# A change to a kernel

A Trainium2 kernel in Tile. Each change is traced through the code before it is run; then its result is given, and at the end why.

## The inputs

From the reference program:

~~~python
D_MODEL = 1024
BATCH = 1
SEQ = 256
DEPTH = 2
CTX_LEN = 256
GRID_W = 64
N_Q_HEADS = 8
N_KV_HEADS = 2
HEAD_DIM = 64
Q_PER_KV = N_Q_HEADS // N_KV_HEADS
ATTN_WIDTH = N_Q_HEADS * HEAD_DIM
KV_WIDTH = N_KV_HEADS * HEAD_DIM
WINDOW = 128
BLOCK = 128
ROPE_BASE = 10000.0
POOL_GROUPS = 4
POOL_GROUP_DIM = 64
POOL_WIDTH = POOL_GROUPS * POOL_GROUP_DIM
POOL_WINDOWS = (2, 4, 8, 16)
FOURIER_GROUPS = 4
FOURIER_GROUP_DIM = 64
FOURIER_WIDTH = FOURIER_GROUPS * FOURIER_GROUP_DIM
N_BRANCHES = 3
IN_SPLITS = (KV_WIDTH, 2 * KV_WIDTH, 2 * KV_WIDTH + ATTN_WIDTH,
             2 * KV_WIDTH + ATTN_WIDTH + POOL_WIDTH,
             2 * KV_WIDTH + ATTN_WIDTH + POOL_WIDTH + FOURIER_WIDTH)
IN_WIDTH = 2 * KV_WIDTH + ATTN_WIDTH + POOL_WIDTH + FOURIER_WIDTH + N_BRANCHES * D_MODEL
D_FF = 2816
CONV_WIDTH = 3
N_MOD = 6
EPS = 1e-6
NEG_INF = -1e30
HEAD_DIM_2 = D_MODEL // 16
SB_HEADS = 6
ML_HEADS = 6
SG_GROUPS = 4
SB_WIDTH = SB_HEADS * HEAD_DIM_2
Q_BLOCK = 128
def setup_inputs(seed=0):
    out = dict(first_inputs(seed))
    for name, value in second_inputs(seed + 1).items():
        if name != "x":
            out[name + "_2"] = value
    return out
def setup_inputs(seed=0):
    import zlib
    import numpy as np
    out = dict(_drawn_inputs(seed))
    spreads = {}
    factors = {'norm_mix': 6.584,
     'norm_ffn': 4.757,
     'attn_sink': 8.0,
     'pool_scale': 8.0,
     'sb_qn_g_2': 8.0,
     'sb_kn_g_2': 8.0,
     'ml_conv_b_2': 5.863,
     'ml_i_b_2': 64.0,
     'sg_vn_g_2': 8.0,
     'sg_b_2': 8.0,
     'out_g_2': 2.893,
     'norm2_g_2': 8.0}
    for name, (base, spread) in spreads.items():
        noise = np.random.default_rng([zlib.crc32(name.encode()), seed]).standard_normal(out[name].shape)
        drawn = base * np.exp(spread * noise) if base else spread * noise
        out[name] = __import__('jax').numpy.asarray(drawn.astype(out[name].dtype))
    for name, factor in factors.items():
        out[name] = (out[name] * factor).astype(out[name].dtype)
    return out
~~~

## The kernel

This version passes the check below. Parts that the changes do not touch are left out, as marked.

~~~python
from contextlib import ExitStack
from itertools import chain
import numpy as np
import concourse.bass as bass
import concourse.tile as tile
from concourse import mybir
from concourse._compat import with_exitstack
F32 = mybir.dt.float32
F32R = mybir.dt.float32r
F16 = mybir.dt.float16
BF16 = mybir.dt.bfloat16
U32 = mybir.dt.uint32
AF = mybir.ActivationFunctionType
OP = mybir.AluOpType
AX = mybir.AxisListType
P = 128
D = 1024
KD = D // P
T = 256
DEPTH = 2
DFF = 2816
NF = DFF // P
EPS = 1e-6
NEG = -1e30
MIN32 = -3.0e38
HALVES = ((slice(0, 64), 0), (slice(64, 128), 1))
class Bank:
    def __init__(self, k, tag):
        self.k = k
        self.t = k.psum(tag)
        self.first = {}
    def mm(self, out, lhsT, rhs, rows=0):
        k = self.k
        first = self.first.get(rows)
        ins = k.nc.tensor.matmul(out, lhsT, rhs, start=first is None, stop=True, skip_group_check=True)
        if first is None:
            self.first[rows] = ins.ins.name
        else:
            k.tc.add_manual_dep(
                ins.ins, first,
                mybir.DependencyInfo(mybir.DependencyClass.NoSync, mybir.DependencyReason.DATA),
                reason="bank bits")
        return ins
class Parts:
    def __init__(self, tiles, part):
        self.tiles, self.part = tiles, part
    def __getitem__(self, i):
        p, k, c = i
        return self.tiles[k // 4][p, 2 * (k % 4) + self.part, c]
class Kernel:
    def __init__(self, tc, ctx, d, out):
        self.tc, self.nc, self.d, self.out = tc, tc.nc, d, out
        self.n = 0
        self.ahead = []
        self.raws = []
        self.hold = []
# ... lines 57 to 69 stand in the diff
        if not last:
            self.scope = self.tc.tile_pool(name=self.name("half"), bufs=1, space=bass.MemoryType.PSUM)
            self.pp2 = self.scope.__enter__()
    BUFS = {"raw": 3, "hi": 3, "lo": 3, "b16": 8, "s8": 3, "t2": 5, "t1": 2, "c1": 7, "m1": 4, "sv": 6, "ac": 1, "gq": 2, "ab": 2}
    def sb(self, shape, tag, dt=F32):
        return self.pool.tile(shape, dt, tag=tag, name=self.name(tag), bufs=self.BUFS.get(tag, 1))
    def s8(self, shape, dt=F32):
        return self.sb(shape, "s8", dt)
    def b16(self, shape, dt=F32):
        return self.sb(shape, "b16", dt)
    def t2(self, shape, dt=F32):
        return self.sb(shape, "t2", dt)
    def copy(self, out, in_, eng="act"):
        if eng == "act":
            self.nc.scalar.activation(out, in_, AF.Copy)
        else:
            self.nc.vector.tensor_copy(out, in_)
    def tt(self, out, a, b, op):
        self.nc.vector.tensor_tensor(out, a, b, op=op)
    def ts(self, out, a, s1, s2, op0, op1=None):
        if op1 is None:
            self.nc.vector.tensor_scalar(out, a, s1, None, op0=op0)
        else:
            self.nc.vector.tensor_scalar(out, a, s1, s2, op0=op0, op1=op1)
    def stt(self, out, a, s, b, op0, op1):
        self.nc.vector.scalar_tensor_tensor(out, a, s, b, op0=op0, op1=op1)
    def act(self, out, in_, fn, **kw):
        self.nc.scalar.activation(out, in_, fn, **kw)
# ... lines 98 to 100 left out
    def transpose(self, out, in_):
        n = in_.shape[0]
        self.nc.tensor.transpose(out, in_, self.ident[:n, :n])
    def raw(self, ap):
        if self.raws:
            return self.raws.pop(0)
        n = ap.shape[-1]
        t = self.sb([P, 1024], "raw")
        self.nc.sync.dma_start(t[:, :n], ap)
        return t[:, :n]
    def unit(self, ap):
        if self.ahead:
            return self.ahead.pop(0)
        n = ap.shape[-1]
        raw = self.raw(ap)
        hi = self.sb([P, 1024], "hi", F32R)[:, :n]
        lo = self.sb([P, 1024], "lo", F32R)[:, :n]
        parts = self.split(raw, hi, lo)
        if self.hold:
            for ins, other in zip(parts, self.hold.pop()):
                self.follow(ins, other)
        return hi, lo
# ... lines 123 to 126 left out
        mm = self.nc.tensor.matmul
        mm(ps, sh, mh, start=first, stop=False)
        mm(ps, sh, ml, start=False, stop=False)
        mm(ps, sl, mh, start=False, stop=last)
    def fm(self, w, x, k0, nk, lo, hi, ps=None, first=True, last=True, wk0=0):
        ps = self.psum("mm") if ps is None else ps
        o = ps[:, :hi - lo]
        for k in range(nk):
            c = slice((wk0 + k) * P, (wk0 + k + 1) * P)
            self.mm3(o, (w[0][:, c], w[1][:, c]), (x[0][:, k0 + k, lo:hi], x[1][:, k0 + k, lo:hi]),
                     first and k == 0, last and k == nk - 1)
        return o
    def setup(self):
        nc, d = self.nc, self.d
        self.cols = {}
        cols = self.sb([P, N_COLS], "k_cols")
# ... lines 143 to 153 left out
        sq = self.sb([P, 3, P], "k_sq")
        nc.sync.dma_start(sq, d["square"][:, :3])
        self.ident, self.ones, self.ones64 = (sq[:, i] for i in range(3))
        tmp = self.t2([P, 2, P])
# ... lines 158 to 163 left out
        self.le_neg, self.lt_neg, self.ident16 = (masks[:, i] for i in range(3))
        self.mhalf = self.sb([P, 32], "k_mhalf")
# ... lines 166 to 177 left out
    def mod_first(self, q, w):
        ps = self.psum("ax")
# ... lines 180 to 183 left out
        rows = self.t2([P, 512])
        self.copy(rows, ps)
        def end():
# ... lines 187 to 189 left out
            p4 = pt.rearrange("p (c j r) -> p c j r", c=2, r=P)
# ... lines 191 to 244 left out
        rows = self.t2([P, 512])
# ... lines 246 to 250 left out
        for half, part in parts.items():
# ... lines 252 to 259 left out
    def pow_rsqrt(self, ms, n, inv, eps=EPS):
        v = self.sb([P, 32], "c1")
        self.ts(v[:, :n], ms, inv, eps, OP.mult, OP.add)
        r = self.sb([P, 32], "c1")
        self.nc.gpsimd.tensor_tensor(r[:, :n], v[:, :n], self.mhalf[:, :n], op=OP.pow)
        return r
    def sums(self, x, *gains):
        n = x[0].shape[-1]
        gains = (None,) + gains
        banks = [Bank(self, "sm") for _ in gains]
        acc = [None] * len(gains)
        for k, xk in enumerate(x):
# ... lines 272 to 288 left out
        for tb in range(ntb):
# ... lines 290 to 303 left out
    def normed(self, x, rb, g, xf=None):
# ... lines 305 to 312 left out
    def head_rms(self, sq, eps=EPS):
        bank = self.psum("sm")
        st, rb = bank[:, :T], bank[:, T:]
        for tb in range(2):
# ... lines 317 to 349 left out
        ms = self.sb([P, 32], "c1")[:, :2]
# ... lines 351 to 354 left out
        gg = self.sb([P, 32], "c1")[:, :KD]
        self.tt(gg, g, self.cols["norm1"][:, 0], OP.mult)
        rb2 = self.across(r2, 2)
        xn = self.normed(x, rb2, gg)
# ... lines 359 to 363 left out
    def norm1(self, x, l, c, ntok, w, fill, tag="sm"):
# ... lines 365 to 420 left out
        for tb, bank in enumerate(banks):
# ... lines 422 to 500 left out
    def project(self, x, name, l, y, c, n, units):
        for m in range(KD):
# ... lines 503 to 507 left out
            for s in range(n // T):
                cs = slice(s * T, (s + 1) * T)
                self.stt(x[m][:, cs], ps[:, cs], self.mods[l][:, c, m, s:s + 1], x[m][:, cs], OP.mult, OP.add)
        return x
    def attention(self, l, kt, qt, vu, o, n):
# ... lines 513 to 516 left out
        def head(m, i, blk):
# ... lines 518 to 520 left out
            nb = nk // P
            if i == 0:
                blk.update(ob=Bank(self, "sm"), nm=self.sb([P, 8], "c1"), den=self.sb([P, 8], "c1"))
            ob, nm, den = blk["ob"], blk["nm"], blk["den"]
            hh = kv * 4 + m
            r = slice(kv * 64, kv * 64 + 64)
            qs = slice(qb * P, (qb + 1) * P)
            bank = Bank(self, "sm")
# ... lines 529 to 554 left out
            e = self.sb([P, 8], "c1")
# ... lines 556 to 558 left out
            e2 = self.sb([P, 8], "c1")
            self.act(e2[:, :2 * nq], e[:, :2 * nq], AF.Exp)
            self.tt(den[:, :2 * nq], den[:, :2 * nq], e2[:, :2 * nq], OP.add)
            rec = self.sb([P, 8], "c1")
# ... lines 563 to 566 left out
            rt = self.psum("sm")[:, :n]
# ... lines 568 to 598 left out
        ps = self.psum("sm")
# ... lines 600 to 603 left out
    def fourier(self, ff, r, m, s):
# ... lines 605 to 607 left out
        for tb in range(2):
# ... lines 609 to 612 left out
        ps = self.psum("sm")[:, :T]
        i = 0
        for tb in range(2):
# ... lines 616 to 619 left out
        cols = slice(s * T, (s + 1) * T)
        self.split(ps, r[0][:, m, cols], r[1][:, m, cols])
    def ffn(self, l, x, n):
# ... lines 623 to 627 left out
        for m in range(NF):
            parts = []
            for half in range(2):
# ... lines 631 to 640 left out
                parts.append(c)
            g = self.t2([P, 512])[:, :n]
            self.act(g, parts[1], AF.Silu)
            v = self.t2([P, 512])[:, :n]
            self.tt(v, parts[0], g, OP.mult)
# ... lines 646 to 650 left out
    def norm2(self, x, g, hold=0):
        rb = self.rms(x)
        self.hold = [self.chain_end] * hold
        return self.normed(x, rb, g)
    def norm2_first(self, x, g, ap, xf):
        ms = self.sums(x)[0]
        xs = self.b16([P, 2, KD, T], F32R)
        for k in range(KD):
            gk = g[:, k:k + 1]
            self.act(xs[:, 0, k], x[k], AF.Copy, scale=gk)
            self.stt(xs[:, 1, k], x[k], gk, xs[:, 0, k].bitcast(F32), OP.mult, OP.subtract)
        ps = self.fm(self.unit(ap), (xs[:, 0], xs[:, 1]), 0, KD, 0, T)
        rb = self.across(self.pow_rsqrt(ms, 2, 1.0 / D), 2)
        xn = self.normed(x, rb, g, xf)
        q = self.t2([P, 2, T])
        self.copy(q[:, 0], ps)
# ... lines 667 to 676 stand in the diff
        nc.sync.dma_start(cst[:, :N_K2], d["k2"][l])
        k2, c = {}, 0
        for name, n in K2:
            k2[name] = cst[:, c:c + n]
            c += n
        self.k2 = k2
        self.sel6 = k2["sel6"].rearrange("p (h e) -> p h e", e=P)
        self.sel2 = k2["sel2"].rearrange("p (h e) -> p h e", e=P)
        def proj(i):
            return self.fm(self.unit(d["w_in2"][l, i]), xn, 0, KD, 0, T)
        sbqk = self.b16([P, 12, T])
        nc.gpsimd.memset(sbqk[:, 6:], 0.0)
        gq = self.sb([P, 2], "gq")
        self.ts(gq[:, 0:1], self.cols["sb_g"][:, l, 0:1], 0.125, None, OP.mult)
        self.copy(gq[:, 1:2], self.cols["sb_g"][:, l, 1:2], "dve")
        ends = {}
        def query_key(n):
            m, i = n % 3, n // 3
            t = sbqk[:, n]
            self.copy(t, proj(n))
            sq = self.t2([P, 512])[:, :T]
            self.act(sq, t, AF.Square)
            spread = self.head_rms(sq)
# ... lines 700 to 708 left out
        def values(n):
# ... lines 710 to 729 left out
        og = self.b16([P, 13, T])
# ... lines 731 to 734 left out
        yt = og[:, 5:]
        yp, halves, state = {}, {}, {}
        self.before = []
# ... lines 738 to 749 left out
        def table(_):
# ... lines 751 to 817 left out
    def stick(self, h, qk, v, wt, yp):
        m, hh = divmod(h, 2)
# ... lines 820 to 823 left out
        rows = slice(hh * 64, hh * 64 + 64)
# ... lines 825 to 830 left out
        sp = a[:, :384]
        self.act(sp, z, AF.Abs)
        self.exp(sp, sp, scale=-1.0)
        self.exp(sp, sp, AF.Ln, bias=1.0)
# ... lines 835 to 846 left out
    def gates_ml(self, l, rows, rt):
        nc = self.nc
        z, a, e = (rt[0:6, i] for i in range(3))
        ib, fb = (self.cols["ml_b"][0:6, l, i:i + 1] for i in range(2))
        self.act(z, rows[1], AF.Identity, bias=fb)
        self.act(a, z, AF.Abs)
        self.exp(e, a, scale=-1.0)
        self.exp(a, e, AF.Ln, bias=1.0)
        lf = e
        self.stt(lf, z, 0.0, a, OP.min, OP.subtract)
        one = self.ones[0:6, 0:1].to_broadcast([6, T])
        f = z
        nc.vector.tensor_tensor_scan(f, one, lf, 0.0, op0=OP.mult, op1=OP.add)
# ... lines 860 to 862 left out
        nc.vector.tensor_tensor_scan(mx, one, ai, 0.0, op0=OP.mult, op1=OP.max)
        nc.vector.memset(rt[:, 3:5], 0.0)
        nm, nmt = rt[:, 3], rt[:, 4]
        self.ts(nm[0:6], mx, -1.0, None, OP.mult)
        self.tt(nmt[0:6], nm[0:6], f, OP.subtract)
        ps = self.psum("sm")
        for tb in range(2):
            self.transpose(ps[:, tb * 6:(tb + 1) * 6], ai[:, tb * P:(tb + 1) * P])
        acol = self.sb([P, 2, 6], "ac")
        self.copy(acol, ps[:, :12].rearrange("p (b h) -> p b h", h=6), "dve")
        return nm, nmt, acol
    def ml_weights(self, h, gate_rows, wt):
        nc = self.nc
        nm, nmt, acol = gate_rows
        eb = Bank(self, "mm")
# ... lines 878 to 892 left out
    def mlstm(self, h, qk, v, t, wt, wk, state):
        nc = self.nc
        m, hh = divmod(h, 2)
# ... lines 896 to 899 left out
        rows = slice(hh * 64, hh * 64 + 64)
# ... lines 901 to 913 left out
        low = wt[:, 2304 + T * m:2304 + T * (m + 1)]
# ... lines 915 to 919 left out
    def spatial(self, l, m, og, v, state, t):
        nc = self.nc
        ws = self.k2["sg_w"].rearrange("p (g t) -> p g t", g=4)
        if m == 0:
            sq = self.t2([P, 512])
            vg = v[:, :, :T]
            self.act(sq.rearrange("p (b c) -> p b c", b=2), vg, AF.Square)
            ss = self.sb([P, 32], "c1")
            nc.vector.tensor_reduce(ss[:, :8], sq.rearrange("p (g e) -> p g e", e=64), axis=AX.X, op=OP.add)
            r = self.pow_rsqrt(ss[:, :8], 8, 1.0 / 64)
            v4 = vg.rearrange("p b (g e) -> p b g e", e=64)
            self.tt(v4, v4, r[:, :8].rearrange("p (b g) -> p b g", b=2)[:, :, :, None].to_broadcast([P, 2, 4, 64]),
                    OP.mult)
            for g in range(4):
                self.tt(ws[:, g], ws[:, g], self.k2["upto"], OP.mult)
            state["v4"] = v4
        v4 = state["v4"]
        sel4 = self.k2["sel4"].rearrange("p (m e) -> p m e", e=P)
        bank = self.psum("sm")
        ps, pb = bank[:, :T], bank[:, T:T + P]
        for gg in range(2):
            g = 2 * m + gg
            for b in range(2):
                nc.tensor.matmul(ps[gg * 64:(gg + 1) * 64, b * P:(b + 1) * P], v4[:, b, g], ws[:, g],
                                 start=True, stop=True)
        nc.tensor.matmul(pb, sel4[:, m], self.k2["sg_b"], start=True, stop=True)
        bb = self.t2([P, 512])[:, :P]
        self.copy(bb, pb)
        gt = self.t2([P, 512])[:, :T]
# ... lines 949 to 1062 stand in the diff
        nc.vector.match_replace(tmp, val[:, :8], src, MIN32)
        nc.vector.max(val[:, 8:], tmp)
        nc.vector.max_index(idx[:, :8], val[:, :8], src)
        nc.vector.max_index(idx[:, 8:], val[:, 8:], tmp)
    def route(self, tb, h, src, tmp, part):
        nc = self.nc
        best, pos, si, idx, e = (part[n][:, tb, h] for n in ("best", "pos", "si", "idx", "e"))
        sv = self.sb([P, 2, 16], "sv")
        for c in range(2):
            self.top16(sv[:, c], si[:, 16 * c:16 * c + 16], src[:, c * P:(c + 1) * P], tmp[:, c * P:(c + 1) * P])
        cand = self.t2([P, 512])
        self.tt(cand[:, :T].rearrange("p (a b) -> p a b", b=16),
                sv[:, 0, :, None].to_broadcast([P, 16, 16]),
                sv[:, 1, None, :].to_broadcast([P, 16, 16]), OP.add)
        self.top16(best, pos, cand[:, :T], cand[:, T:])
        nb = self.sb([P, 1], "m1")
        self.ts(nb, best[:, 0:1], -1.0, None, OP.mult)
        s = self.sb([P, 1], "m1")
        self.act(e, best, AF.Exp, bias=nb, accum_out=s)
        r = self.sb([P, 1], "m1")
        nc.vector.reciprocal(r, s)
        self.ts(e, e, r, None, OP.mult)
        t = self.sb([P, 2, 16], "sv")
        pu = t.bitcast(U32)
        self.ts(pu[:, 0], pos, 4, None, OP.logical_shift_right)
        self.ts(pu[:, 1], pos, 15, None, OP.bitwise_and)
        wk = self.t2([P, 1024], F16)
        ab = self.sb([P, 2, 32], "ab", F16)
        self.copy(ab[:, 0], pu.rearrange("p i k -> p (i k)"), "dve")
        self.copy(ab[:, 1], si, "dve")
        p4 = ab[:, 0].rearrange("p (i k) -> p i k", i=2)
        s4 = ab[:, 1].rearrange("p (i n) -> p i n", i=2)
        iota = self.iota16[:, None, :]
        eq = wk[:, :512].rearrange("p (i k n) -> p i k n", i=2, k=16)
        for i in range(2):
            self.tt(eq[:, i], p4[:, i, :, None].to_broadcast([P, 16, 16]), iota.to_broadcast([P, 16, 16]), OP.is_equal)
            self.tt(eq[:, i], eq[:, i], s4[:, i, None, :].to_broadcast([P, 16, 16]), OP.mult)
        f = self.sb([P, 2, 16], "sv")
        nc.vector.tensor_reduce(f.rearrange("p i k -> p (i k)"), eq.rearrange("p i k n -> p (i k) n"),
                                axis=AX.X, op=OP.add)
        self.stt(idx, f[:, 0], float(P), f[:, 1], OP.mult, OP.add)
# ... lines 1104 to 1111 left out
N_COLS = sum(int(np.prod(s)) for _, s in COLS)
K2 = [("before", P), ("after", P), ("mones", P), ("upto", P), ("sg_w", 4 * P), ("sg_b", P),
      ("sel6", 6 * P), ("sel2", 3 * P), ("sel4", 2 * P)]
N_K2 = sum(n for _, n in K2)
# ... lines 1116 to 1122 left out
def _rows(w, width):
    L, _, do = w.shape
    a = w.reshape(L, 4, 2, P, do // width, width).transpose(0, 4, 1, 3, 2, 5)
    return np.ascontiguousarray(a).reshape(L, do // width, 4, P, 2 * width)
# ... lines 1127 to 1135 left out
def _layout(i):
# ... lines 1137 to 1139 left out
    A = {}
    xin = np.concatenate([i["x"][0], i["ctx"][0]], 0)
    A["xin"] = np.ascontiguousarray(xin.T.reshape(KD, P, 512).transpose(1, 0, 2))
    w = i["w_mod"]
    A["w_mod0"] = np.ascontiguousarray(
        w[0, :, :2 * D].reshape(KD, P, 2, 4, 256).transpose(3, 1, 0, 2, 4)).reshape(4, P, KD, 512)
    A["w_mod"] = np.ascontiguousarray(
        w.reshape(DEPTH, KD, P, 6, D).transpose(0, 3, 1, 2, 4)).reshape(DEPTH * 48, P, D)[16:]
    A["w_mod"][:24] = w[0, :, 2 * D:5 * D].reshape(4, 2, P, 3, 2, 512).transpose(3, 4, 0, 2, 1, 5).reshape(24, P, D)
    w = i["w_in"]
    qh = np.concatenate([np.arange(64) + 64 * h for h in (0, 4, 1, 5, 2, 6, 3, 7)])
    gate = np.concatenate([1280 + b * D + m * P + q for m in range(KD) for b in range(3)])
    A["w_in"] = _blocks(w[:, :, np.concatenate([q, 256 + qh, 1024 + t, gate, P + q])])
    A["w_vu"] = _rows(w[:, :, np.concatenate([P + q, 768 + t])], 384)[:, 0]
    A["w_br"] = _blocks(np.concatenate([i["w_br_attn"][:, qh], i["w_br_pool"], i["w_br_four"]], 1))
    for n in ("w_out", "w_up", "w_down"):
        A[n] = _blocks(i[n])
    pw = np.zeros((DEPTH, P, 2, P), f)
    for g in range(4):
        r = (g % 2) * 64
        pw[:, r:r + 64, g // 2, r:r + 64] = i["pool_w"][:, g]
    A["pool_w"] = pw
    A["attn_sink"] = i["attn_sink"]
    w = i["w_in_2"]
    cut = np.cumsum([0, 384, 384, 384, 768, 384, 384, 6, 6, 256, 256])
# ... lines 1165 to 1170 stand in the diff
    A["w_if"] = wif.reshape(DEPTH, P, KD * 38)
    A["w_out2"] = _blocks(i["w_out_2"])
    A["peer_wq"] = _blocks(i["peer_wq_2"])
    A["peer_keys"] = np.ascontiguousarray(i["peer_keys_2"].transpose(0, 1, 4, 2, 3))
    for n in range(DEPTH):
        A[f"peer_uv{n}"] = np.concatenate([i["peer_u_2"][n], i["peer_v_2"][n]], 1)
    two = lambda a: np.concatenate([a, a], 0)
    conv = np.moveaxis(_feat(i["conv_w"]), 2, -1)
    mconv = np.moveaxis(_feat(i["ml_conv_w_2"]), 2, -1)
    A["cols"] = _cols(
        norm_mix=_feat(i["norm_mix"]), norm_ffn=_feat(i["norm_ffn"]), norm_final=_feat(i["norm_final"]),
        pool_scale=_feat(i["pool_scale"]), conv_w=conv, b_mod=_feat(i["b_mod"].reshape(DEPTH, 6, D)),
        cond=np.stack([_feat(i["c"][0]), _feat(i["c_ctx"])], -1),
        norm1=_feat(i["norm1_g_2"]), norm2=_feat(i["norm2_g_2"]),
        sb_g=two(np.stack([i["sb_qn_g_2"].T, i["sb_kn_g_2"].T], -1)), ml_conv_w=mconv,
        ml_conv_b=_feat(i["ml_conv_b_2"]), ml_b=np.stack([i["ml_i_b_2"].T, i["ml_f_b_2"].T], -1),
        sg_vn=_feat(i["sg_vn_g_2"]), out_g=_feat(i["out_g_2"]),
# ... lines 1188 to 1190 left out
    A["square"] = np.ascontiguousarray(np.stack(
        [np.eye(P, dtype=f), np.ones((P, P), f), (q[:, None] // 64 == q[None, :] // 64).astype(f),
# ... lines 1193 to 1202 left out
    cs = np.zeros((P, 2, P))
    for g in range(2):
        r = slice(64 * g, 64 * g + 64)
        cs[r, 0, r], cs[r, 1, r] = np.cos(c64) / P, np.sin(c64) / P
# ... lines 1207 to 1210 left out
    for g, wdw in enumerate((2, 4, 8, 16)):
        lo, hi = np.clip(t - wdw // 2, 0, T), np.clip(t - wdw // 2 + wdw, 0, T)
# ... lines 1213 to 1215 left out
    k2 = np.zeros((DEPTH, P, N_K2), f)
    sel = lambda rows, cols: (np.arange(P)[:, None] == (rows * 1)[None, :]).astype(f)
# ... lines 1218 to 1257 left out
~~~

## The check

Each version is built for the chip and then run in the instruction-level simulator with its race detector on. The run must end, and the outputs must be finite and agree with the reference within bounds. A version can fail by a data race, a semaphore race, a deadlock, NaN or inf, wrong values, a read of memory that it has not written, or a refusal by the build. The simulator fills memory that was never written with NaN and refuses most reads of bytes that still belong to an earlier tile. Tile gives a tile its slot at its first write; tiles of one tag take their slots in the order in which the code first writes them, while other ready work may be reordered; a deadlock over slots is found when the kernel is built. The race detector takes semaphore waits and drains, with what follows from them, as order. Queue order serves between TensorE's matmuls and transposes, except in the row-tile case below; on another engine it does not order a compute instruction's write after an earlier compute instruction's read, whatever the distance. It also counts as data races, when nothing orders them, two engines on one PSUM bank and 32-partition quadrant, reads included; two matmuls from different row tiles of one tiling mode into one bank and quadrant; and two Pool instructions in which different Q7 cores both read or both write the same 16 partitions, the cores being counted from each operand's start partition. A wait on an engine's compute instruction covers its earlier compute instructions. Most reads of SBUF or PSUM bytes last written under another tensor's name are refused, padding included.

## Change 1, to the kernel above

~~~diff
--- before.py
+++ after.py
@@ -57,13 +57,14 @@
         self.pool = ctx.enter_context(tc.tile_pool(name="sb", bufs=1))
         self.pp = ctx.enter_context(tc.tile_pool(name="ps", bufs=1, space=bass.MemoryType.PSUM))
         self.pp2 = self.scope = None
+        self.sm_bufs = 4
         self.psum_pool()
     def name(self, s):
         self.n += 1
         return f"{s}_{self.n}"
     def psum(self, tag):
         pool = self.pp2 if tag == "sm" else self.pp
-        return pool.tile([P, 512], F32, tag=tag, name=self.name(tag), bufs={"mm": 3, "sm": 4, "ax": 1}[tag])
+        return pool.tile([P, 512], F32, tag=tag, name=self.name(tag), bufs={"mm": 3, "sm": self.sm_bufs, "ax": 1}[tag])
     def psum_pool(self, last=False):
         if self.scope is not None:
             self.scope.__exit__(None, None, None)
@@ -667,10 +668,9 @@
         self.tt(q[:, 0], q[:, 0], rb[:, :T], OP.mult)
         return xn, q
     def block2(self, x, xn):
-        for l in range(DEPTH):
-            self.mixing(l, x, self.norm2(x, self.cols["norm1"][:, l], 3) if l else xn)
-            x = self.peer(l, x)
-            self.psum_pool(l + 1 == DEPTH)
+        self.mixing(0, x, xn)
+        self.experts(x)
+        self.psum_pool(True)
     def mixing(self, l, x, xn):
         nc, d = self.nc, self.d
         cst = self.b16([P, 4096])
@@ -949,114 +949,446 @@
         self.stt(gt.rearrange("p (b t) -> p b t", b=2), ps.rearrange("p (b t) -> p b t", b=2),
                  self.cols["sg_vn"][:, l, m:m + 1], bb[:, None, :].to_broadcast([P, 2, P]), OP.mult, OP.add)
         self.tt(t, og[:, 3 + m], gt, OP.mult)
-    def peer(self, l, x):
-        nc, d = self.nc, self.d
-        table = d[f"peer_uv{l}"]
-        g = self.cols["norm2"][:, l]
+    def experts(self, x):
         keep = self.b16([P, 4096])
         xf = keep[:, :2048].rearrange("p (k t) -> p k t", k=KD)
         later = keep[:, 2048:].rearrange("p (h c) -> p h c", h=8)
-        xn, q = self.norm2_first(x, g, d["peer_wq"][l, 0], xf)
+        xn, q = self.norm2_first(x, self.cols["norm2"][:, 0], self.d["peer_wq"][0, 0], xf)
         self.psum_pool()
+        self.sm_bufs = 2
         route = self.b16([P, 2, 2048])
-        part = {}
+        self.part = {"x": route[:, :, D:]}
         c = 0
         for name, n in (("best", 16), ("pos", 16), ("si", 32), ("idx", 16), ("e", 16), ("act", 16), ("w", 16)):
-            part[name] = route[:, :, c:c + 8 * n].rearrange("p b (h k) -> p b h k", k=n)
+            self.part[name] = route[:, :, c:c + 8 * n].rearrange("p b (h k) -> p b h k", k=n)
             c += 8 * n
         for name in ("pos", "si", "idx"):
-            part[name] = part[name].bitcast(U32)
-        now = {}
-        def scores(h):
-            nonlocal q
-            c0 = 0 if h else 1
-            if h:
-                q = self.t2([P, 2, T])
-            for c in range(c0, 2):
-                self.copy(q[:, c], self.fm(self.unit(d["peer_wq"][l, 2 * h + c]), xn, 0, KD, 0, T))
-            keys = self.raw(d["peer_keys"][l, h].rearrange("p c n -> p (c n)")).rearrange("p (c n) -> p c n", c=2)
-            ps = self.psum("mm")
-            for tb in range(2):
-                for c in range(2):
-                    nc.tensor.matmul(ps[:, tb * T + c * P:tb * T + (c + 1) * P], q[:, c, tb * P:(tb + 1) * P],
-                                     keys[:, c], start=True, stop=True)
-            s = now[h] = self.t2([P, 512])
-            self.copy(s[:, :T], ps[:, :T])
-            self.copy(later[:, h], ps[:, T:])
-        def routed(tb, h):
-            if tb == 0:
-                scores(h)
-                s = now.pop(h)
-                src, tmp = s[:, :T], s[:, T:]
-            else:
-                src, tmp = later[:, h], self.t2([P, 512])[:, :T]
-            self.route(tb, h, src, tmp, part)
-        units = [(tb, h) for tb in range(2) for h in range(8)]
-        routed(*units[0])
-        routed(*units[1])
+            self.part[name] = self.part[name].bitcast(U32)
+        self.done = set()
+        stream = self.b16([P, 4096])
+        self.xtm = stream[:, :2 * D].rearrange("p (b c) -> p b c", b=2)
+        self.kept = stream[:, 2 * D:]
+        first = self.first_routes(x, xf, xn, q, later)
+        self.run(first, (0, 0, 1))
+        self.stage(0, 0, first, 1.35)
+        mix = [self.mixed(b) for b in range(2)]
+        self.stage(0, 1, chain(first, mix[0]), 3.2)
+        self.stage(1, 0, chain(mix[0], mix[1]), 3.2)
+        self.stage(1, 1, mix[1], 1)
+    def run(self, work, key):
+        while key not in self.done:
+            next(work)
+    def stage(self, l, tb, work, rate):
+        nc = self.nc
+        table = self.d[f"peer_uv{l}"]
+        part = {n: p[:, tb] for n, p in self.part.items()}
+        y = None
         behind = []
-        bank = {}
-        def weigh(tb, h, k, rows):
-            w = part["w"][:, tb, h, k:k + 2]
-            self.tt(w, w, part["e"][:, tb, h, k:k + 2], OP.mult)
+        due = n = 0.0
+        def weigh(h, k, rows):
+            w = part["w"][:, h, k:k + 2]
+            self.tt(w, w, part["e"][:, h, k:k + 2], OP.mult)
             dg = self.sb([P, 2, P], "lo")
             for i in range(2):
                 self.act(dg[:, i], self.ident, AF.Copy, scale=w[:, i:i + 1])
             for i in range(2):
                 for c in range(2):
-                    nc.tensor.matmul(bank["y"][c], dg[:, i], rows[:, i, D + 512 * c:D + 512 * (c + 1)],
+                    nc.tensor.matmul(y[c], dg[:, i], rows[:, i, D + 512 * c:D + 512 * (c + 1)],
                                      start=h == 0 and k + i == 0, stop=h == 7 and k + i == 15)
-        for n, (tb, h) in enumerate(units):
-            if h == 0:
-                xt = bank["x"] = route[:, tb, 2048 - D:]
-                for k in range(0, KD, 4):
-                    ps = self.psum("mm")
-                    for i in range(4):
-                        self.transpose(ps[:, i * P:(i + 1) * P], xf[:, k + i, tb * P:(tb + 1) * P])
-                    self.copy(xt[:, k * P:(k + 4) * P], ps)
-                bank["y"] = [self.pp2.tile([P, 512], F32, tag=f"y{c}", name=self.name("y"), bufs=1) for c in range(2)]
+        for h in range(8):
+            self.run(work, (l, tb, h))
             for k in range(0, 16, 2):
                 rows = self.b16([P, 2, 2 * D])
                 for i in range(2):
                     nc.gpsimd.indirect_dma_start(
                         out=rows[:, i], out_offset=None, in_=table[:, :],
-                        in_offset=bass.IndirectOffsetOnAxis(ap=part["idx"][:, tb, h, k + i:k + i + 1], axis=0))
+                        in_offset=bass.IndirectOffsetOnAxis(ap=part["idx"][:, h, k + i:k + i + 1], axis=0))
                 for i in range(2):
-                    self.nc.vector.scalar_tensor_tensor(
-                        rows[:, i, :D], bank["x"], 1.0, rows[:, i, :D], op0=OP.mult, op1=OP.mult,
-                        accum_out=part["act"][:, tb, h, k + i:k + i + 1])
+                    nc.vector.scalar_tensor_tensor(
+                        rows[:, i, :D], part["x"], 1.0, rows[:, i, :D], op0=OP.mult, op1=OP.mult,
+                        accum_out=part["act"][:, h, k + i:k + i + 1])
                     if i == 0 and behind:
+                        if y is None:
+                            y = [self.pp2.tile([P, 512], F32, tag=f"y{c}", name=self.name("y"), bufs=1)
+                                 for c in range(2)]
                         weigh(*behind.pop())
-                self.act(part["w"][:, tb, h, k:k + 2], part["act"][:, tb, h, k:k + 2], AF.Gelu_apprx_tanh)
-                behind.append((tb, h, k, rows))
-                if k == 4 and n + 2 < len(units):
-                    routed(*units[n + 2])
-            if h < 7:
-                continue
-            weigh(*behind.pop())
-            self.peer_out(l, tb, x, bank["y"])
-        return x
-    def peer_out(self, l, tb, x, y):
-        ts = slice(tb * P, (tb + 1) * P)
-        if l + 1 < DEPTH:
-            for c in range(2):
-                yt = self.t2([P, 512])
-                self.copy(yt, y[c])
+                self.act(part["w"][:, h, k:k + 2], part["act"][:, h, k:k + 2], AF.Gelu_apprx_tanh)
+                behind.append((h, k, rows))
+                due += rate
+                while n + 1 <= due:
+                    next(work, None)
+                    n += 1
+        weigh(*behind.pop())
+        xt = self.xtm[:, tb]
+        for c in range(2):
+            cs = slice(512 * c, 512 * c + 512)
+            self.tt(xt[:, cs], xt[:, cs], y[c], OP.add)
+            if l + 1 == DEPTH:
+                nc.sync.dma_start(self.out[0, tb * P:(tb + 1) * P, cs], xt[:, cs])
+    def first_routes(self, x, xf, xn, q, later):
+        nc, d = self.nc, self.d
+        now = {}
+        def tokens(out, src, tb):
+            for k in range(0, KD, 4):
                 ps = self.psum("mm")
-                for m in range(4):
-                    self.transpose(ps[:, m * P:(m + 1) * P], yt[:, m * P:(m + 1) * P])
-                for m in range(4):
-                    xk = x[4 * c + m][:, ts]
-                    self.tt(xk, xk, ps[:, m * P:(m + 1) * P], OP.add)
-            return
-        for c in range(2):
+                for i in range(4):
+                    self.transpose(ps[:, i * P:(i + 1) * P], src[k + i][:, tb * P:(tb + 1) * P])
+                self.copy(out[:, k * P:(k + 4) * P], ps)
+        for tb in range(2):
+            for h in range(8):
+                if tb == 0:
+                    if h:
+                        q = self.t2([P, 2, T])
+                    for c in range(0 if h else 1, 2):
+                        self.copy(q[:, c], self.fm(self.unit(d["peer_wq"][0, 2 * h + c]), xn, 0, KD, 0, T))
+                        yield
+                    keys = self.raw(d["peer_keys"][0, h].rearrange("p c n -> p (c n)"))
+                    ps = self.psum("mm")
+                    for b in range(2):
+                        for c in range(2):
+                            nc.tensor.matmul(ps[:, b * T + c * P:b * T + (c + 1) * P], q[:, c, b * P:(b + 1) * P],
+                                             keys[:, c * P:(c + 1) * P], start=True, stop=True)
+                    s = self.t2([P, 512])
+                    self.copy(s[:, :T], ps[:, :T])
+                    self.copy(later[:, h], ps[:, T:])
+                    src, tmp = s[:, :T], s[:, T:]
+                    if h == 0:
+                        tokens(self.part["x"][:, 0], [xf[:, k] for k in range(KD)], 0)
+                else:
+                    src, tmp = later[:, h], self.t2([P, 512])[:, :T]
+                self.route(tb, h, src, tmp, self.part)
+                self.done.add((0, tb, h))
+                yield
+                if tb == 0 and h == 3:
+                    for b in range(2):
+                        tokens(self.xtm[:, b], x, b)
+                        yield
+                if tb == 1 and h == 0:
+                    tokens(self.part["x"][:, 1], [xf[:, k] for k in range(KD)], 1)
+                    yield
+    def t4(self):
+        return self.sb([P, 1024], "hi")
+    def rows_product(self, xT, units, n, per=2):
+        ps = self.psum("mm")[:, :n]
+        k = 0
+        for ap in units:
+            w = self.raw(ap)
+            for i in range(per):
+                self.nc.tensor.matmul(ps, xT[:, k], w[:, i * n:(i + 1) * n], start=k == 0, stop=k == KD - 1)
+                k += 1
+            if k < KD:
+                yield
+        return ps
+    def token_rms(self, x):
+        ss = self.sb([P, 32], "c1")
+        self.act(self.t4(), x, AF.Square, accum_out=ss[:, :1])
+        return self.pow_rsqrt(ss[:, :1], 1, 1.0 / D)
+    def turn(self, out, x, gain=None):
+        for k in range(0, KD, 4):
             ps = self.psum("mm")
-            for m in range(4):
-                self.transpose(ps[:, m * P:(m + 1) * P], x[4 * c + m][:, ts])
-            row = self.t2([P, 512])
-            self.copy(row, ps)
-            self.tt(row, row, y[c], OP.add)
-            self.nc.sync.dma_start(self.out[0, ts, c * 512:(c + 1) * 512], row)
+            for i in range(4):
+                self.transpose(ps[:, i * P:(i + 1) * P], x[:, (k + i) * P:(k + i + 1) * P])
+            o = out[:, k:k + 4]
+            p4 = ps.rearrange("p (k t) -> p k t", k=4)
+            if gain is None:
+                self.copy(o, p4)
+            else:
+                self.tt(o, p4, gain[:, k:k + 4, None].to_broadcast([P, 4, P]), OP.mult)
+    def mixed(self, b):
+        nc, d = self.nc, self.d
+        l = 1
+        x = self.xtm[:, b]
+        if b == 0:
+            cst = self.cst = self.b16([P, 4096])
+            nc.sync.dma_start(cst[:, :N_K2], d["k2"][l])
+            gains = d["gains"]
+            nc.sync.dma_start(cst[:, N_K2:N_K2 + D + T],
+                              bass.AP(tensor=gains.tensor, offset=gains.offset, ap=[[0, P], [1, D + T]]))
+            nc.sync.dma_start(cst[:, 4092:], d["sgb"])
+        cst = self.cst
+        k2, c = {}, 0
+        for name, n in K2:
+            k2[name] = cst[:, c:c + n]
+            c += n
+        norm2g, vn = cst[:, c:c + D], cst[:, c + D:c + D + T]
+        small, sgb = cst[:, c + D + T:4092], cst[:, 4092:]
+        conv_carry = small[:, :18].rearrange("p (m j) -> p m j", j=3)
+        acol0 = small[:, 18:24]
+        f_carry, m_carry = small[0:6, 24:25], small[0:6, 25:26]
+        r = self.token_rms(x)
+        xr = self.t4()
+        self.act(xr, x, AF.Copy, scale=r[:, :1])
+        yield
+        tile_a = self.s8([P, 2048])
+        xT = tile_a[:, :D].rearrange("p (k t) -> p k t", k=KD)
+        og = tile_a[:, D:D + 640]
+        self.turn(xT, xr, self.cols["norm1"][:, l])
+        del xr
+        yield
+        tile_v = self.s8([P, 2048])
+        if b == 0:
+            self.values = [self.kept[:, 768:768 + 774], None]
+            gqk = self.gqk = self.sb([P, 2], "gq")
+            self.ts(gqk[:, 0:1], self.cols["sb_g"][:, l, 0:1], 0.125, None, OP.mult)
+            self.copy(gqk[:, 1:2], self.cols["sb_g"][:, l, 1:2], "dve")
+        else:
+            self.values[1] = tile_v[:, 768:768 + 774]
+        gqk = self.gqk
+        sv = [v[:, :384] for v in self.values if v is not None]
+        mv = [v[:, 384:774].rearrange("p (h e) -> p h e", e=65) for v in self.values if v is not None]
+        sgv = tile_v[:, 1542:1542 + T]
+        ps = yield from self.rows_product(xT, [d["w_v2"][l, 0, u] for u in range(4)], 512)
+        self.act(sgv, ps[:, :T], AF.Gelu_apprx_tanh)
+        self.copy(sv[b][:, :T], ps[:, T:], "dve")
+        yield
+        ps = yield from self.rows_product(xT, [d["w_v2"][l, 1, u] for u in range(4)], 512)
+        self.copy(sv[b][:, T:], ps[:, :P], "dve")
+        self.copy(mv[b][:, :, :64], ps[:, P:].rearrange("p (h e) -> p h e", e=64))
+        nc.vector.memset(mv[b][:, :, 64:], 1.0)
+        yield
+        qk = self.t4()[:, :768]
+        for i in range(2):
+            ps = yield from self.rows_product(xT, [d["w_c2"][i, u] for u in range(4)], 512)
+            self.act(og[:, 384 + i * P:384 + (i + 1) * P], ps[:, 384:], AF.Gelu_apprx_tanh)
+            self.copy(qk[:, 384 * i:384 * i + 384], ps[:, :384], "dve")
+            yield
+        sq = self.t4()[:, :768]
+        self.act(sq, qk, AF.Square)
+        ss = self.sb([P, 32], "c1")
+        nc.vector.tensor_reduce(ss[:, :12], sq.rearrange("p (h e) -> p h e", e=64), axis=AX.X, op=OP.add)
+        del sq
+        r = self.pow_rsqrt(ss[:, :12], 12, 1.0 / 64)
+        q3 = qk.rearrange("p (h e) -> p h e", e=64)
+        self.tt(q3, q3, r[:, :12, None].to_broadcast([P, 12, 64]), OP.mult)
+        yield
+        mlt = self.t4()[:, :768]
+        ps = yield from self.rows_product(xT, [d["w_c2"][2, u] for u in range(4)], 512)
+        self.copy(mlt[:, :512], ps)
+        yield
+        ps = yield from self.rows_product(xT, [d["w_f2"][u] for u in range(4)], 422)
+        self.copy(mlt[:, 512:], ps[:, :T])
+        self.act(og[:, :P], ps[:, T:384], AF.Tanh, scale=0.5)
+        pif = small[:, 32:70]
+        self.copy(pif, ps[:, 384:422], "dve")
+        yield
+        ps = yield from self.rows_product(xT, [d["w_g2"][u] for u in range(2)], 256, 4)
+        self.act(og[:, P:384], ps, AF.Tanh, scale=0.5)
+        self.ts(og[:, :384], og[:, :384], 0.5, 0.5, OP.mult, OP.add)
+        yield
+        tile_q = self.s8([P, 2048])
+        qT = tile_q[:, :384]
+        kT = [self.kept[:, :384], tile_q[:, 384:768]][:b + 1]
+        mqT = tile_q[:, 768:1152]
+        mkT = [self.kept[:, 384:768], tile_q[:, 1152:1536]][:b + 1]
+        for i, o in enumerate((qT, kT[b])):
+            ps = self.psum("mm")[:, :384]
+            for m in range(3):
+                self.transpose(ps[:, m * P:(m + 1) * P], qk[:, (3 * i + m) * P:(3 * i + m + 1) * P])
+            self.act(o, ps, AF.Copy, scale=gqk[:, i:i + 1])
+        del qk, q3
+        yield
+        cvt = self.t4()
+        cb = cvt[:, :786].rearrange("p (m t) -> p m t", t=131)
+        for i in range(2):
+            ps = self.psum("mm")[:, :384]
+            for m in range(3):
+                self.transpose(ps[:, m * P:(m + 1) * P], mlt[:, (3 * i + m) * P:(3 * i + m + 1) * P])
+            self.copy(cb[:, 3 * i:3 * i + 3, 3:], ps.rearrange("p (m t) -> p m t", t=P))
+        if b:
+            self.copy(cb[:, :, :3], conv_carry, "dve")
+        else:
+            nc.vector.memset(cb[:, :, :3], 0.0)
+            self.copy(conv_carry, cb[:, :, 128:], "dve")
+        del mlt
+        yield
+        for i, o in enumerate((mqT, mkT[b])):
+            for j in range(3):
+                m = 3 * i + j
+                w = self.cols["ml_conv_w"][:, l, 4 * m:4 * m + 4]
+                a = o[:, j * P:(j + 1) * P]
+                self.ts(a, cb[:, m, 3:], w[:, 3:4], self.cols["ml_conv_b"][:, l, m:m + 1], OP.mult, OP.add)
+                for s in range(1, 4):
+                    self.stt(a, cb[:, m, 3 - s:131 - s], w[:, 3 - s:4 - s], a, OP.mult, OP.add)
+            yield
+            self.act(o, o, AF.Silu)
+        del cb, cvt
+        yield
+        nb = b + 1
+        nh = 2 if b else 3
+        n = nh * nb * P
+        yb = Bank(self, "ax")
+        for g in range(6 // nh):
+            bank = Bank(self, "sm")
+            z = bank.t[:, :n]
+            z4 = z.rearrange("p (h j t) -> p h j t", h=nh, j=nb)
+            for i in range(nh):
+                m, hh = divmod(g * nh + i, 2)
+                rows = HALVES[hh][0]
+                for j in range(nb):
+                    bank.mm(z4[:, i, j], kT[j][rows, m * P:(m + 1) * P], qT[rows, m * P:(m + 1) * P])
+            sp = self.t2([P, 512])[:, :n]
+            s4 = sp.rearrange("p (h j t) -> p h j t", h=nh, j=nb)
+            self.act(sp, z, AF.Abs)
+            self.act(sp, sp, AF.Exp, scale=-1.0)
+            self.act(sp, sp, AF.Ln, bias=1.0)
+            self.stt(sp, z, 0.0, sp, OP.max, OP.add)
+            self.tt(s4[:, :, b], s4[:, :, b], k2["before"][:, None, :].to_broadcast([P, nh, P]), OP.mult)
+            for i in range(nh):
+                bank.mm(z4[:, i, b], self.ident16, self.lt_neg)
+            bank.mm(z, k2["after"], sp)
+            if b:
+                for i in range(nh):
+                    bank.mm(z4[:, i, 0], k2["mones"], s4[:, i, 1])
+            yield
+            self.act(sp, z, AF.Exp)
+            for i in range(nh):
+                h = g * nh + i
+                for j in range(nb):
+                    yb.mm(yb.t[:, h * 64:(h + 1) * 64], s4[:, i, j], sv[j][:, h * 64:(h + 1) * 64])
+            yield
+        y = self.t4()
+        self.copy(y[:, :384], yb.t[:, :384], "dve")
+        yield
+        ps = self.psum("mm")
+        self.transpose(ps[:38, :P], pif)
+        rt = self.t2([P, 512])
+        rz, ra, re, nm = (rt[0:6, i * P:(i + 1) * P] for i in range(4))
+        ib, fb = (self.cols["ml_b"][0:6, l, i:i + 1] for i in range(2))
+        self.act(rz, ps[32:38, :P], AF.Identity, bias=fb)
+        self.act(ra, rz, AF.Abs)
+        self.act(re, ra, AF.Exp, scale=-1.0)
+        self.act(ra, re, AF.Ln, bias=1.0)
+        self.stt(re, rz, 0.0, ra, OP.min, OP.subtract)
+        one = self.ones[0:6, 0:1].to_broadcast([6, P])
+        nc.vector.tensor_tensor_scan(rz, one, re, 0.0, op0=OP.mult, op1=OP.add)
+        if b:
+            self.ts(rz, rz, f_carry, None, OP.add)
+        self.stt(ra, ps[0:6, :P], ib, rz, OP.add, OP.subtract)
+        nc.vector.tensor_tensor_scan(re, one, ra, 0.0, op0=OP.mult, op1=OP.max)
+        if b:
+            self.ts(re, re, m_carry, None, OP.max)
+        else:
+            self.copy(f_carry, rz[:, P - 1:], "dve")
+            self.copy(m_carry, re[:, P - 1:], "dve")
+        self.ts(nm, re, -1.0, None, OP.mult)
+        self.tt(re, nm, rz, OP.subtract)
+        yield
+        ps = self.psum("mm")
+        self.transpose(ps[:, :6], ra)
+        self.transpose(ps[:, 6:12], re)
+        ac = self.sb([P, 2, 6], "ac")
+        acol = [acol0, ac[:, 0]][:nb]
+        self.copy(acol[b], ps[:, :6], "dve")
+        low = ac[:, 1]
+        self.act(low, ps[:, 6:12], AF.Exp, scale=2.0)
+        yield
+        out = Bank(self, "ax")
+        for g in range(6 // nh):
+            eb = Bank(self, "sm")
+            e4 = eb.t[:, :n].rearrange("p (h j t) -> p h j t", h=nh, j=nb)
+            w = self.t2([P, 512])[:, :n]
+            w4 = w.rearrange("p (h j t) -> p h j t", h=nh, j=nb)
+            sel = k2["sel6"].rearrange("p (h e) -> p h e", e=P)
+            for i in range(nh):
+                h = g * nh + i
+                for j in range(nb):
+                    eb.mm(e4[:, i, j], sel[0:6, h], nm)
+                eb.mm(e4[:, i, b], self.le_neg, self.ident16)
+                for j in range(nb):
+                    self.act(w4[:, i, j], e4[:, i, j], AF.Exp, bias=acol[j][:, h:h + 1])
+            yield
+            sb = Bank(self, "sm")
+            q4 = sb.t[:, :n].rearrange("p (h j t) -> p h j t", h=nh, j=nb)
+            for i in range(nh):
+                m, hh = divmod(g * nh + i, 2)
+                rows = HALVES[hh][0]
+                for j in range(nb):
+                    sb.mm(q4[:, i, j], mkT[j][rows, m * P:(m + 1) * P], mqT[rows, m * P:(m + 1) * P])
+            self.stt(w, sb.t[:, :n], 0.125, w, OP.mult, OP.mult)
+            for i in range(nh):
+                h = g * nh + i
+                for j in range(nb):
+                    out.mm(out.t[:, h * 65:(h + 1) * 65], w4[:, i, j], mv[j][:, h])
+            yield
+        o65 = out.t[:, :390].rearrange("p (h e) -> p h e", e=65)
+        self.copy(y[:, 384:768].rearrange("p (h e) -> p h e", e=64), o65[:, :, :64], "dve")
+        cv = self.sb([P, 32], "c1")
+        nc.vector.memset(cv[:, :16], EPS)
+        dn = self.sb([P, 32], "c1")
+        self.act(dn[:, :6], o65[:, :, 64], AF.Square)
+        self.tt(dn[:, :6], dn[:, :6], low, OP.max)
+        self.ts(cv[:, 6:12], dn[:, :6], EPS, None, OP.mult)
+        yield
+        sq = self.t2([P, 512])[:, :T]
+        self.act(sq, sgv, AF.Square)
+        ss = self.sb([P, 32], "c1")
+        nc.vector.tensor_reduce(ss[:, :4], sq.rearrange("p (g e) -> p g e", e=64), axis=AX.X, op=OP.add)
+        r = self.pow_rsqrt(ss[:, :4], 4, 1.0 / 64)
+        v3 = sgv.rearrange("p (g e) -> p g e", e=64)
+        self.tt(v3, v3, r[:, :4, None].to_broadcast([P, 4, 64]), OP.mult)
+        ws = k2["sg_w"].rearrange("p (g t) -> p g t", g=4)
+        if b == 0:
+            self.tt(ws, ws, k2["upto"][:, None, :].to_broadcast([P, 4, P]), OP.mult)
+        yield
+        bank = Bank(self, "sm")
+        for g in range(4):
+            bank.mm(bank.t[:, g * 64:(g + 1) * 64], ws[:, g], v3[:, g])
+        gt = self.t2([P, 512])[:, :T]
+        self.tt(gt, bank.t[:, :T], vn, OP.mult)
+        for g in range(4):
+            c = slice(g * 64, (g + 1) * 64)
+            self.stt(y[:, 768 + g * 64:832 + g * 64], gt[:, c], sgb[:, g:g + 1], og[:, 384 + g * 64:448 + g * 64],
+                     OP.add, OP.mult)
+        yield
+        sq = self.t4()
+        self.act(sq, y, AF.Square)
+        ss = self.sb([P, 32], "c1")
+        nc.vector.tensor_reduce(ss[:, :16], sq.rearrange("p (h e) -> p h e", e=64), axis=AX.X, op=OP.add)
+        del sq
+        self.stt(ss[:, :16], ss[:, :16], 1.0 / 64, cv[:, :16], OP.mult, OP.add)
+        r = self.sb([P, 32], "c1")
+        nc.gpsimd.tensor_tensor(r[:, :16], ss[:, :16], self.mhalf[:, :16], op=OP.pow)
+        y3 = y.rearrange("p (h e) -> p h e", e=64)
+        self.tt(y3, y3, r[:, :16, None].to_broadcast([P, 16, 64]), OP.mult)
+        self.tt(y[:, 384:768], y[:, 384:768], og[:, :384], OP.mult)
+        yield
+        self.turn(xT, y, self.cols["out_g"][:, l])
+        del y, y3
+        yield
+        for g in range(2):
+            ps = yield from self.rows_product(xT, [d["w_o2"][g, u] for u in range(4)], 512)
+            c = slice(512 * g, 512 * g + 512)
+            self.tt(x[:, c], x[:, c], ps, OP.add)
+            yield
+        r = self.token_rms(x)
+        xt = self.part["x"][:, b]
+        self.stt(xt, x, r[:, :1], norm2g, OP.mult, OP.mult)
+        yield
+        self.turn(xT, xt)
+        yield
+        for g in range(4):
+            ps = yield from self.rows_product(xT, [d["w_q2"][g, u] for u in range(4)], 512)
+            q = self.t2([P, 512])
+            self.copy(q, ps)
+            yield
+            ps = self.psum("mm")
+            for i in range(4):
+                self.transpose(ps[:, i * P:(i + 1) * P], q[:, i * P:(i + 1) * P])
+            qt = self.t2([P, 512])
+            self.copy(qt, ps)
+            keys = self.raw(d["peer_keys2"][g])
+            ps = self.psum("mm")
+            for i in range(4):
+                nc.tensor.matmul(ps[:, i * P:(i + 1) * P], qt[:, i * P:(i + 1) * P], keys[:, i * P:(i + 1) * P],
+                                 start=True, stop=True)
+            s = self.t2([P, 512])
+            self.copy(s, ps)
+            yield
+            for i in range(2):
+                tmp = self.t2([P, 512])[:, :T]
+                self.route(b, 2 * g + i, s[:, i * T:(i + 1) * T], tmp, self.part)
+                self.done.add((l, b, 2 * g + i))
+                yield
     def top16(self, val, idx, src, tmp):
         nc = self.nc
         nc.vector.max(val[:, :8], src)
@@ -1165,6 +1497,20 @@
     part = lambda *n: np.concatenate([np.arange(cut[m], cut[m + 1]) for m in n])
     A["w_in2"] = _blocks(w[:, :, part(0, 1, 3, 5, 8)])
     A["w_v2"] = _rows(w[:, :, part(9, 2, 4)], 512)
+    w1 = w[1:]
+    A["w_c2"] = _rows(w1[:, :, np.concatenate([part(0), part(8)[:128], part(1), part(8)[128:], part(3)[:512]])], 512)[0]
+    wf = np.zeros((1, D, 422), f)
+    wf[..., :384] = w1[:, :, np.concatenate([part(3)[512:], part(5)[:128]])]
+    wf[..., 384:390], wf[..., 416:422] = w1[:, :, part(6)], w1[:, :, part(7)]
+    A["w_f2"] = _rows(wf, 422)[0, 0]
+    A["w_g2"] = np.ascontiguousarray(
+        w1[0][:, part(5)[128:]].reshape(2, 4, P, 256).transpose(0, 2, 1, 3)).reshape(2, P, 1024)
+    A["w_o2"] = _rows(i["w_out_2"][1:], 512)[0]
+    A["w_q2"] = _rows(i["peer_wq_2"][1:], 512)[0]
+    A["peer_keys2"] = np.ascontiguousarray(
+        i["peer_keys_2"][1].reshape(4, 2, 2, P, P).transpose(0, 4, 1, 2, 3)).reshape(4, P, 512)
+    A["gains"] = np.concatenate([i["norm2_g_2"][1], i["sg_vn_g_2"][1]])
+    A["sgb"] = np.ascontiguousarray(i["sg_b_2"][1].T)
     wif = np.zeros((DEPTH, P, KD, 38), f)
     for m, c in ((6, 0), (7, 32)):
         wif[..., c:c + 6] = w[:, :, part(m)].reshape(DEPTH, KD, P, 6).transpose(0, 2, 1, 3)
~~~

### Trace

1. The hunks, in order.
- Hunk 1: the `sm` PSUM tag takes its depth from `self.sm_bufs`, initially 4.
- Hunk 2: `block2` runs `mixing(0)`, `experts`, `psum_pool(True)`; the layer-1 `mixing` and `norm2` calls go.
- Hunk 3: `peer` and `peer_out` give way to `experts`, `stage`, `first_routes`, `rows_product`, `token_rms`, `turn` and `mixed`. Tags touched: `b16` (`keep`, `route`, `stream`, `cst`, `rows`), `s8`, `hi` (through `t4`), `lo`, `raw`, `t2`, `c1`, `gq`, `ac`; PSUM `mm`, `ax`, `sm`, `y0`, `y1`.
- Hunk 4: host arrays `w_c2`, `w_f2`, `w_g2`, `w_o2`, `w_q2`, `peer_keys2`, `gains`, `sgb`.

2. Do the PSUM banks fit? Pool `ps` holds `mm` 3 + `ax` 1 = 4 banks. After `self.psum_pool()` and `self.sm_bufs = 2`, the new `half` pool holds `sm` 2 + `y0` 1 + `y1` 1 = 4. The total is 8 of 8. The line `self.sm_bufs = 2` precedes the first `sm` tile of that pool, which closes it.

3. Do the column maps overlap? The named parts of `route` take 8 × (16+16+32+16+16+16+16) = 1024 columns, and `"x"` starts at `D` = 1024. `N_K2` = 20 × 128 = 2560. The `gains` DMA writes 2560:3840, `small` is 3840:4092 with highest index 70, and `sgb` is 4092:4096. `kept` is 2048 wide: keys 0:384, `mkT` 384:768, values 768:1542. `tile_v` uses 768:1542 and `sgv` 1542:1798. `og` is `tile_a` 1024:1664. All ranges are disjoint and in bounds.

4. Does the interleaving read `xtm` or `part` too early? `first_routes` yields 2 + 7×3 + 2 = 25 times for tb 0 and 9 times for tb 1, 34 in all. `stage(0, 0)` makes 64 × 1.35 = 86 `next` calls, so `first` is exhausted there, and `tokens(self.xtm[:, b], x, b)` is traced before `self.tt(xt[:, cs], xt[:, cs], y[c], OP.add)`. `mixed(0)` starts only in `stage(0, 1)`, after that addition, and has 88 yields against 204 calls. `mixed(1)` starts in `stage(1, 0)`, after block 1 has been updated, and rewrites only `part[:, 1]`. Every key that `run` asks for is added before its generator ends.

5. Can a tag run out of slots?
- `hi` (3): `xr` dies at `turn`; `qk` and `sq`, then `qk` and `mlt`, then `mlt` and `cvt`, then `y` and `sq`. At most two are live.
- `s8` (3): `tile_a`, `tile_v`, `tile_q` per block. All readers of block 0's tiles are traced before `mixed(1)` writes its own.
- `ax` (1): `yb` is copied out before `out` is first written.
- `mm` (3): `rows_product` holds one bank across yields, and `stage` takes no `mm` tile.
- `c1` (7): `cv` stays live across `dn`, `ss`, `v`, `r`, `ss`, and each of those dies soon.
- `b16` (8): `keep`, `route`, `stream`, two `rows` and later `cst` make six. The tag of `x` and of the tiles of `normed` is in lines left out, so this count cannot be completed.
No cycle shows in the printed lines.

6. Is every new name written before its first read? For b = 0, `cb[:, :, :3]` is memset and `cb[..., 3:]` copied before `conv_carry` takes columns 128:131. `f_carry`, `m_carry` and `acol0` are written at b = 0 and the first two are read only under `if b`. `mv` gets columns 0:64 by copy and column 64 by memset. `og` gets 384:640, 0:128 and 128:384 before `self.ts(og[:, :384], ...)`. `pif` takes `ps[:, 384:422]`, which the 422-column matmul writes in full, zeros of `wf` included. `rt` is read on partitions 0:6 only, and `transpose` uses `ident[:6, :6]`. `cv[:, :16]` is memset. `y` is filled over 0:384, 384:768 and 768:1024 before `self.act(sq, y, AF.Square)`. No unwritten read appears.

7. Are the operands legal? The Trainium skill's page "PSUM — Partial Sum Buffer" allows a VectorE instruction at most one tensor input from PSUM and bars GpSimd from it. `self.stt(sp, z, 0.0, sp, ...)`, `self.stt(w, sb.t[:, :n], 0.125, w, ...)`, `self.stt(ra, ps[0:6, :P], ib, rz, ...)` and `self.tt(xt, xt, y[c])` each have one. The GpSimd `pow` reads `c1` tiles and `mhalf` in SBUF. Widths are n = 3×1×128 = 384 for b = 0 and 2×2×128 = 512 for b = 1, and `out` needs 6×65 = 390, all within 512 columns.

8. The score matmuls of the stick-breaking loop. The line is `bank.mm(z4[:, i, j], kT[j][rows, m * P:(m + 1) * P], qT[rows, m * P:(m + 1) * P])` with `rows = HALVES[hh][0]`. For b = 0, g = 0:
- i = 0: head 0, rows 0:64, columns 0:128, `start=True`.
- i = 1: head 1, rows 64:128, columns 128:256, `start=False`.
- i = 2: head 2, rows 0:64, columns 256:384.
Each stationary operand is 64 × 128, so each output covers partitions 0:128, all four quadrants of the one tile `bank.t`. For g = 1 the heads are 3, 4, 5 with rows 64:128, 0:64, 64:128. For b = 1, the last group g = 2 has head 4 on rows 0:64 in columns 0:256 and head 5 on rows 64:128 in columns 256:512.

9. Are these different row tiles? The Trainium skill's page "TensorE: Matmul & The Clock Gate" states that the row position of a tile follows the SBUF start partition of the operands, and that matmuls in distinct row groups run concurrently. Start partitions 0 and 64 with 64 rows each are two row tiles of one mode. That page also states that matmuls start and end in program order, but order of starts and ends does not exclude overlap.

10. Does anything order head 1 after head 0 completes? `Bank.mm` adds one edge to the first matmul, of class `DependencyClass.NoSync`, which fixes queue order and carries no semaphore. Both matmuls read `kT[0]` and `qT`, written by the two `self.act(o, ps, AF.Copy, scale=gqk[...])` calls well before, so any wait for operands points at ScalarE, not at head 0's matmul. No `yield` and no other engine's instruction lies between them; `self.act(sp, z, AF.Abs)` comes after the loop. Tile gives two TensorE instructions queue order only, and the check does not accept that across row tiles. Disjoint columns do not help, since the conflict is counted per bank and quadrant. The pair is an unordered access to one bank on every schedule.

11. The mLSTM line `sb.mm(q4[:, i, j], mkT[j][rows, ...], mqT[rows, ...])` alternates the same halves into one `sm` bank, so the fault repeats there, later in `mixed(0)`.

12. The remaining banks. The accumulation bits hold: the first matmul of each `Bank` writes all four quadrants with `start=True`, clearing the bank's bits, so later first writes to other columns overwrite, and `ident16`, `after` and `mones` matmuls add. `yb.mm`, `out.mm` and the spatial matmuls contract over all 128 rows. `eb.mm(e4[:, i, j], sel[0:6, h], nm)` always starts at partition 0, one row tile. In `stage`, `y[c]` opens with `start` at h = 0, k + i = 0 and closes at h = 7, k + i = 15. ScalarE and VectorE reads of one `mm` tile are serialised by Tile's tracking of same-bank pairs of two engines.

13. Weighing. The printed lines show no space overflow, slot cycle, illegal operand or unwritten read; the `b16` count and SBUF total rest on lines left out and remain only possible build faults. The row-tile conflict of steps 8 to 10 is certain and is met in `mixed(0)`, group 0, between heads 0 and 1, before any output is compared; step 11 follows it. The forecast is a data race on a PSUM bank.

Verdict before the run: it fails with a data race (chance of passing: 10 in 100).

### Result

The version failed with a data race.

~~~text
PsumBankConflict: PSUM bank conflict (core 0): PE WRITE(sm_2703_15325) and the earlier PE WRITE(sm_2703_15325) both use PSUM bank 6, partitions 0-31, and nothing orders them: the earlier instruction is PE instruction #8122 and engine PE is only synchronized with PE instructions through #8111. PSUM collision: two Tensor Engine matmuls from different row tiles (stationary operands at SBUF partitions 0 and 64, tiling mode 64x128) write the same PSUM bank quadrant (partitions 0-127 and 0-127) without ordering. The PE array runs different row tiles of one tiling mode concurrently; on trn2 this is NRT error 1004 (PSUM_COLLISION) at 4 or more fp32 columns per matmul and silently wrong sums at 1-2 columns.
Prior Instruction I-15326 :  PE Matmult wait:S[Activation_49]>=1251 out=[dt.float32@sm_2703_15325_set:[[512, 128], [1, 128]]] in=[dt.float32@s8_2694_15256_set:[[2048, 64], [1, 128]], dt.float32@b16_2241_12507_set+2048:[[4096, 64], [1, 128]]] start_tensor_calc=True stop_tensor_calc=True tile_size=(64, 128) tile_position=(0, 0) 
Current Instruction I-15327 :  PE Matmult out=[dt.float32@sm_2703_15325_set+128:[[512, 128], [1, 128]]] in=[dt.float32@s8_2694_15256_set+131072:[[2048, 64], [1, 128]], dt.float32@b16_2241_12507_set+264192:[[4096, 64], [1, 128]]] start_tensor_calc=False stop_tensor_calc=True tile_size=(64, 128) tile_position=(64, 0) 
~~~

## Trying a fix

Step 8 found this fault. Instructions I-15326 and I-15327 are the score matmuls of heads 0 and 1: positions (0, 0) and (64, 0), columns from 0 and from 128 of `sm_2703_15325`. The repair must keep each bank to one row half; the step 11 loop needs the same.

~~~diff
--- before.py
+++ after.py
@@ -1215,13 +1215,14 @@
         yield
         nb = b + 1
-        nh = 2 if b else 3
-        n = nh * nb * P
+        groups = ((0, 2), (4,), (1, 3), (5,)) if b else ((0, 2, 4), (1, 3, 5))
         yb = Bank(self, "ax")
-        for g in range(6 // nh):
+        for hs in groups:
+            nh = len(hs)
+            n = nh * nb * P
             bank = Bank(self, "sm")
             z = bank.t[:, :n]
             z4 = z.rearrange("p (h j t) -> p h j t", h=nh, j=nb)
             for i in range(nh):
-                m, hh = divmod(g * nh + i, 2)
+                m, hh = divmod(hs[i], 2)
                 rows = HALVES[hh][0]
                 for j in range(nb):
@@ -1243,5 +1244,5 @@
             self.act(sp, z, AF.Exp)
             for i in range(nh):
-                h = g * nh + i
+                h = hs[i]
                 for j in range(nb):
                     yb.mm(yb.t[:, h * 64:(h + 1) * 64], s4[:, i, j], sv[j][:, h * 64:(h + 1) * 64])
@@ -1284,5 +1285,7 @@
         yield
         out = Bank(self, "ax")
-        for g in range(6 // nh):
+        for hs in groups:
+            nh = len(hs)
+            n = nh * nb * P
             eb = Bank(self, "sm")
             e4 = eb.t[:, :n].rearrange("p (h j t) -> p h j t", h=nh, j=nb)
@@ -1291,5 +1294,5 @@
             sel = k2["sel6"].rearrange("p (h e) -> p h e", e=P)
             for i in range(nh):
-                h = g * nh + i
+                h = hs[i]
                 for j in range(nb):
                     eb.mm(e4[:, i, j], sel[0:6, h], nm)
@@ -1301,5 +1304,5 @@
             q4 = sb.t[:, :n].rearrange("p (h j t) -> p h j t", h=nh, j=nb)
             for i in range(nh):
-                m, hh = divmod(g * nh + i, 2)
+                m, hh = divmod(hs[i], 2)
                 rows = HALVES[hh][0]
                 for j in range(nb):
@@ -1307,5 +1310,5 @@
             self.stt(w, sb.t[:, :n], 0.125, w, OP.mult, OP.mult)
             for i in range(nh):
-                h = g * nh + i
+                h = hs[i]
                 for j in range(nb):
                     out.mm(out.t[:, h * 65:(h + 1) * 65], w4[:, i, j], mv[j][:, h])
~~~

Each group now holds heads of one parity, so its score bank sees one row half; a reused slot waits for the old bank's ScalarE or VectorE readers. Widths stay at most 512 and no tag gains a live tile. Block 1 has four groups per loop, which adds four yields in all, within the calls available. Groups of one head bring dimensions of size one. The main risk is a fault later in `mixed`, which the race kept from view. Chance of passing: 76 in 100.

The patched version passed the check.

The run confirms that with `groups` by head parity no race is found and the outputs agree; the patched version was not run on a chip. It cures both loops, though no run tested the `sb.mm` hunk alone. It gives up block 1's three equal groups for four. "The repair must keep each bank to one row half" is too strong: a semaphore wait between the row tiles would also order them. That a score bank "sees one row half" holds of its 64-row matmuls only: in the stick-breaking loop the `ident16`, `after` and, for block 1, `mones` matmuls contract over all 128 rows into the same bank, and the check accepts them there.

## Why change 1 failed

The rule comes from the Trainium skill's page "PSUM — Partial Sum Buffer": different row tiles must not write one bank and quadrant at once, and software has to order them. That page reports error 1004 on a chip at four or more fp32 columns; these matmuls write 128, so by that page a run on a chip would raise that error. How the passing `stick` and `mlstm` guard their `rows` matmuls lies in lines left out.

The trace in hindsight. Steps 8 to 10 decided it. One number in step 3 is off: the highest index of `small` in use is 69, 70 being the end of the slice `small[:, 32:70]`; its conclusion stands.

Step 5 rested on left-out lines for the `b16` count, and step 13 left the SBUF total open; the run reached the simulator, so the build found space and no slot deadlock. The second fault of step 11, `sb.mm` on alternating `rows`, was not reached by the failing run; the patched version does not have it, since its `sb.mm` takes heads of one parity in each bank.

To carry over. Where a change puts matmuls of fewer than 128 rows into one PSUM bank and quadrant, list the SBUF start partition of each matmul's operands. In one tiling mode differing starts are different row tiles, which queue order and disjoint columns do not separate; other banks or a wait do.
